# A change to a kernel

A Trainium2 kernel in raw Bass. Each change is traced through the code before it is run; then its result is given, and at the end why.

## The inputs

From the reference program:

~~~python
D_MODEL = 1024
BATCH = 1
SEQ = 1024
DEPTH = 1
HEAD_DIM = 64
FOX_HEADS = 8
SWA_HEADS = 8
SWA_KV_HEADS = 2
SWA_GROUP = SWA_HEADS // SWA_KV_HEADS
MIX_WIDTH = (FOX_HEADS + SWA_HEADS) * HEAD_DIM
Q_BLOCK = 128
WINDOW = 128
FOX_Q_W = FOX_HEADS * HEAD_DIM
FOX_K_W = FOX_HEADS * HEAD_DIM
FOX_V_W = FOX_HEADS * HEAD_DIM
FOX_F_W = FOX_HEADS
SWA_Q_W = SWA_HEADS * HEAD_DIM
SWA_K_W = SWA_KV_HEADS * HEAD_DIM
SWA_V_W = SWA_KV_HEADS * HEAD_DIM
IN_WIDTH = FOX_Q_W + FOX_K_W + FOX_V_W + FOX_F_W + SWA_Q_W + SWA_K_W + SWA_V_W
PEER_HEADS = 8
PEER_QUERY_DIM = 256
PEER_HALF = PEER_QUERY_DIM // 2
N_KEYS = 128
N_EXPERTS = N_KEYS * N_KEYS
PEER_TOPK = 16
PEER_CHUNK = 128
N_MOD = 6
RMS_EPS = 1e-6
NEG_INF = -1e30
kernel_name = "hymba_fox_swa_peer_block"
_drawn_inputs = setup_inputs
def setup_inputs(seed: int = 0) -> dict:
    key = jax.random.key(seed)
    ks = jax.random.split(key, 16)
    D = D_MODEL
    nrm = jax.random.normal
    f32 = jnp.float32
    return {
        "x": nrm(ks[0], (BATCH, SEQ, D), f32),
        "c": nrm(ks[1], (BATCH, D), f32),
        "w_ada": nrm(ks[2], (DEPTH, D, N_MOD * D), f32) * (0.5 * D ** -0.5),
        "b_ada": nrm(ks[3], (DEPTH, N_MOD * D), f32) * 0.1,
        "g_pre_mix": 1.0 + 0.05 * nrm(ks[4], (DEPTH, D), f32),
        "g_post_mix": 1.0 + 0.05 * nrm(ks[5], (DEPTH, D), f32),
        "g_pre_ffn": 1.0 + 0.05 * nrm(ks[6], (DEPTH, D), f32),
        "g_post_ffn": 1.0 + 0.05 * nrm(ks[7], (DEPTH, D), f32),
        "w_in": nrm(ks[8], (DEPTH, D, IN_WIDTH), f32) * D ** -0.5,
        "b_fgate": 3.0 + 0.5 * nrm(ks[9], (DEPTH, FOX_HEADS), f32),
        "swa_sinks": 0.5 * nrm(ks[10], (DEPTH, SWA_HEADS), f32),
        "w_out": nrm(ks[11], (DEPTH, MIX_WIDTH, D), f32) * MIX_WIDTH ** -0.5,
        "w_query": nrm(ks[12], (DEPTH, D, PEER_HEADS * PEER_QUERY_DIM), f32) * D ** -0.5,
        "sub_keys": nrm(ks[13], (DEPTH, PEER_HEADS, 2, N_KEYS, PEER_HALF), f32) * PEER_HALF ** -0.5,
        "w_u": nrm(ks[14], (DEPTH, N_EXPERTS, D), f32) * D ** -0.5,
        "w_v": nrm(ks[15], (DEPTH, N_EXPERTS, D), f32) * D ** -0.5,
    }
def setup_inputs(seed=0):
    import zlib
    import numpy as np
    out = dict(_drawn_inputs(seed))
    spreads = {}
    factors = {'g_post_ffn': 4.009}
    for name, (base, spread) in spreads.items():
        noise = np.random.default_rng([zlib.crc32(name.encode()), seed]).standard_normal(out[name].shape)
        drawn = base * np.exp(spread * noise) if base else spread * noise
        out[name] = __import__('jax').numpy.asarray(drawn.astype(out[name].dtype))
    for name, factor in factors.items():
        out[name] = (out[name] * factor).astype(out[name].dtype)
    return out
~~~

## The kernel

This version passes the check below. Parts that the changes do not touch are left out, as marked.

~~~python
from contextlib import ExitStack
import numpy as np
import concourse.bass as bass
from concourse import mybir
F32 = mybir.dt.float32
F16 = mybir.dt.float16
U32 = mybir.dt.uint32
ALU = mybir.AluOpType
ACT = mybir.ActivationFunctionType
AX_X = mybir.AxisListType.X
P = 128
BANK = 512
D = 1024
T = 1024
KD = D // P
# ... lines 16 to 18 left out
FOX_H, SWA_H, SWA_KV = 8, 8, 2
# ... lines 20 to 27 left out
V_W = (FOX_H + SWA_KV) * HD
PH = 8
NG = 2 * PH
NK = 128
TOPK = 16
SLOTS = PH * TOPK
N_EXP = NK * NK
NBLK = N_EXP // P
GT = 2
TD = T - GT * P
GQ = GT * SLOTS
GRING, GBATCH = 4, 16
PIECE = 64
N_PIECE = TD // PIECE
# ... lines 42 to 44 left out
SCALE = HD ** -0.5
S_H = 16.0
# ... lines 47 to 52 stand in the diff
    def ps(name, shape, dt=F32):
        return ctx.enter_context(nc.psum_tensor(name, shape, dt))
    def sem(name):
        s = ctx.enter_context(nc.semaphore(name))
        ctx.callback(nc.sync.sem_clear, s)
        return s
    return sb, ps, sem
# ... lines 60 to 63 left out
def behind(eng, sem, value):
    if not isinstance(value, int) or value > 0:
        eng.wait_ge(sem, value)
class Chain:
    def __init__(self, eng, sem, start=0, waited=None):
        self.eng, self.sem, self.n, self.start, self.waited = eng, sem, 0, start, waited
# ... lines 70 to 76 left out
def modulation(nc, dram, kept):
    SLICE = BANK
    NS = N_MOD * D // SLICE
    RING = 2
    with ExitStack() as ctx:
        sb, ps, sem = ctx_tools(nc, ctx)
# ... lines 83 to 95 left out
        def _(sp):
            sp.dma_start(c_raw[:, :], dram["c"].rearrange("b (p k) -> (b p) k", k=KD)).then_inc(small_in, 16)
            sp.dma_start(mod[:, :], dram["b_ada"][0:1, :].broadcast_to([P, N_MOD * D])).then_inc(small_in, 16)
            for i, name in enumerate(("g_pre_mix", "g_post_mix", "g_pre_ffn", "g_post_ffn")):
                sp.dma_start(gains[:, i, :], dram[name][0:1, :].broadcast_to([P, D])).then_inc(small_in, 16)
# ... lines 101 to 112 left out
        def _(pe):
            pe.wait_ge(wide_done, 1)
            with pe.Fori(0, NS // RING) as it:
                for n in range(RING):
                    pe.wait_ge(w_in[n], 16 * it + 16)
                    pe.wait_ge(slice_kept, it * RING + n + 1)
                    for k in range(KD):
                        mm = nc.tensor.matmul(out[n][:, :], c_wide[:, k, :], w[:, n, k, :],
# ... lines 121 to 143 left out
def norm_and_turn(nc, kept, tag, scale_row, shift_row, h_hi, h_lo, h_rows):
    x, ident = kept["x"], kept["ident"]
    with ExitStack() as ctx:
        sb, ps, sem = ctx_tools(nc, ctx)
# ... lines 148 to 150 left out
        turned = [ps(f"{tag}_ps{i}", [P, 2, BANK]) for i in range(2)]
# ... lines 152 to 197 left out
        def _(pe):
            for t in range(TT):
# ... lines 200 to 202 left out
                for k in range(KD):
                    tr = nc.tensor.transpose(turned[t % 2][:, k // 4, (k % 4) * P:(k % 4 + 1) * P],
                                             h[:, t % 2, k * P:(k + 1) * P], ident[:, :])
                tr.then_inc(h_turned_sem, 1)
def project_in(nc, dram, scratch, kept, h_hi, h_lo):
    DESCALE = 1.0 / (S_H * S_U)
    with ExitStack() as ctx:
        sb, ps, sem = ctx_tools(nc, ctx)
        RING = 2
# ... lines 212 to 227 left out
        made, taken, v_made, v_taken = sem("i_made"), sem("i_taken"), sem("i_vmade"), sem("i_vtaken")
# ... lines 229 to 358 left out
    ident, causal = kept["ident"], kept["causal"]
    with ExitStack() as ctx:
        sb, ps, sem = ctx_tools(nc, ctx)
# ... lines 362 to 367 left out
        turned = ps("fx_t", [P, 2 * BANK])
        mixed = [ps(f"fx_o{i}", [P, HD]) for i in range(2)]
        head_in = [sem(f"fx_in{i}") for i in range(2)]
        scored, masked, maxed, probed = (sem(f"fx_{n}") for n in ("scored", "masked", "maxed", "probed"))
        turn_made, turn_kept, mix_made, inv_made, mix_kept = (
            sem(f"fx_{n}") for n in ("turned", "tkept", "mixm", "invm", "mixk"))
# ... lines 374 to 490 left out
def swa_attention(nc, dram, scratch, kept):
    ident = kept["ident"]
    G = SWA_GROUP
    with ExitStack() as ctx:
        sb, ps, sem = ctx_tools(nc, ctx)
# ... lines 496 to 505 left out
        turned = ps("sw_t", [P, G, 2 * P])
        mixed = [ps(f"sw_o{i}", [P, G, HD]) for i in range(2)]
        load, scored, biased, tops, maxed, lessed, probed = (
            sem(f"sw_{n}") for n in ("load", "scored", "biased", "tops", "maxed", "lessed", "probed"))
        turn_made, turn_kept, mix_made, totaled, inv_made, mix_kept, stored = (
            sem(f"sw_{n}") for n in ("turned", "tkept", "mixm", "tot", "invm", "mixk", "stored"))
# ... lines 512 to 618 left out
def project_out(nc, dram, scratch, kept, y):
    ident = kept["ident"]
    with ExitStack() as ctx:
        sb, ps, sem = ctx_tools(nc, ctx)
# ... lines 623 to 626 left out
        turned = ps("wo_t", [P, 2 * BANK])
# ... lines 628 to 647 left out
        def _(pe):
            def turn(t):
# ... lines 650 to 652 left out
                for k in range(KD):
                    tr = nc.tensor.transpose(turned[:, k * P:(k + 1) * P], m[:, t % 2, k * P:(k + 1) * P], ident[:, :])
                tr.then_inc(turn_made, 1)
            turn(0)
            for t in range(TT):
# ... lines 658 to 662 left out
                for k in range(KD):
                    if t == 0:
                        pe.wait_ge(wlo_made, k + 1)
                    for a, wt, first, last in ((m_hi, w_hi, k == 0, False), (m_hi, w_lo, False, False),
                                               (m_lo, w_hi, False, k == KD - 1)):
                        for half in range(2):
                            cols = slice(half * BANK, (half + 1) * BANK)
                            mm = nc.tensor.matmul(acc[t % 2][:, cols], a[:, t % 2, k * P:(k + 1) * P], wt[:, k, cols],
# ... lines 671 to 702 left out
def add_normed(nc, tag, x, y, gate_row, eps, store_to):
    with ExitStack() as ctx:
        sb, ps, sem = ctx_tools(nc, ctx)
# ... lines 706 to 742 left out
def peer_queries(nc, dram, scratch, h_hi, h_lo):
    with ExitStack() as ctx:
        sb, ps, sem = ctx_tools(nc, ctx)
# ... lines 746 to 750 left out
        hi_made, lo_made, made, taken = sem("pq_hi"), sem("pq_lo"), sem("pq_made"), sem("pq_taken")
# ... lines 752 to 756 left out
        def _(sp):
            def turn(it):
                for s in range(2):
                    behind(sp, lo_made, it * 2 + s - 1)
                    sp.dma_start(w[:, s], w_view[:, :, bass.ds((it * 2 + s) * P, P)]).then_inc(w_in[s], 16)
            turns(sp, NP, turn)
        @block.scalar
        def _(act):
            def turn(it):
                for s in range(2):
                    act.wait_ge(w_in[s], 16 * it + 16)
                    behind(act, made, it * 2 + s - 1)
                    nc.scalar.activation(w_hi[:, s], w[:, s], ACT.Copy, scale=S_U).then_inc(hi_made, 1)
# ... lines 770 to 774 left out
                    nc.scalar.activation(rows[:, 1 - s, :], acc[1 - s][:, :], ACT.Copy, scale=1.0 / (S_H * S_U)) \
                        .then_inc(taken, 1)
# ... lines 777 to 779 left out
            nc.scalar.activation(rows[:, 1, :], acc[1][:, :], ACT.Copy, scale=1.0 / (S_H * S_U)).then_inc(taken, 1)
        @block.vector
        def _(dve):
            with dve.Fori(0, NP) as it:
                for s in range(2):
                    dve.wait_ge(hi_made, it * 2 + s + 1)
                    nc.vector.scalar_tensor_tensor(w_lo[:, s], w[:, s], S_U, w_hi[:, s],
                                                   ALU.mult, ALU.subtract).then_inc(lo_made, 1)
        @block.tensor
        def _(pe):
            def turn(it):
                for s in range(2):
                    pe.wait_ge(lo_made, it * 2 + s + 1)
                    behind(pe, taken, it * 2 + s - 1)
                    for c in range(KD):
                        for wt, h, first, last in ((w_hi, h_hi, c == 0, False), (w_hi, h_lo, False, False),
                                                   (w_lo, h_hi, False, c == KD - 1)):
                            for half in range(2):
                                cols = slice(half * BANK, (half + 1) * BANK)
                                mm = nc.tensor.matmul(acc[s][:, cols], wt[:, s, c, :], h[:, c, cols],
                                                      start=first, stop=last)
                    mm.then_inc(made, 1)
            turns(pe, NP, turn)
        @block.gpsimd
        def _(pool):
            with pool.Fori(0, NP) as it:
                for s in range(2):
                    pool.wait_ge(taken, it * 2 + s + 1)
                    pool.dma_start(scratch["pq"][:, bass.ds(it * 2 + s, 1), :].rearrange("p g t -> p (g t)"),
                                   rows[:, s, :]).then_inc(stored[s], 16)
            for s in range(2):
# ... lines 811 to 820 stand in the diff
    SUB = 4
    SUBS = GATE_TOK // SUB
# ... lines 823 to 828 stand in the diff
        keys_t = arena[:, 0, :].rearrange("p (g k) -> p g k", g=NG)
        q = [arena[:, 1 + i, :].rearrange("p (g k) -> p g k", g=NG) for i in range(2)]
        sc = [arena[:, 3 + i, :].rearrange("p (g k) -> p g k", g=NG) for i in range(2)]
        rest = arena[:, 5, :].rearrange("p (g k) -> p g k", g=NG)
        cand, cand_rest = (arena[:, 6 + i, :].rearrange("p (h a b) -> p h a b", h=PH, a=TOPK) for i in range(2))
        keys = sc[0]
        gates = [arena[:, 4 * i:4 * i + 4, :].rearrange("p a b -> p (a b)").rearrange("p (k t) -> p k t", k=NK)
                 for i in range(2)]
        val = sb("pk_val", [P, PH, 2, TOPK])
        idx, idx_f = sb("pk_idx", [P, PH, 2, TOPK], U32), sb("pk_idx_f", [P, PH, 2, TOPK])
# ... lines 839 to 851 stand in the diff
        hot_ps = ps("x_gate", [P, SUB * NK])
# ... lines 853 to 864 stand in the diff
            sem(f"g_{n}") for n in ("expert", "idx", "dotted", "kept", "gelu", "coef", "freed"))
        g_in = [sem(f"g_in{i}") for i in range(GRING)]
        block = ctx.enter_context(nc.Block())
        CHAIN = 17
        def pick_blocks(it, s):
            for b in range(PICK_B):
                j = s * PICK_B + b
# ... lines 872 to 894 stand in the diff
                        sp.dma_start(q[s], scratch["pq"][:, :, bass.ds((it * 2 + s + 2) * P, P)]).then_inc(q_in[s], 16)
            pick_turn(0)
            with sp.Fori(1, TT // 2 - 1) as it:
                pick_turn(it)
            pick_turn(TT // 2 - 1)
# ... lines 900 to 906 stand in the diff
                        sp.wait_ge(taken, it * (8 * SUBS) + (p + 1) * PIECE_STEPS * SUBS)
                        sp.dma_start(scratch["gates"][:, bass.ds(it * 2 + p, 1), :].rearrange("p a n -> p (a n)"),
                                     gates[p].rearrange("p k t -> p (k t)")).then_inc(gate_st[p], 16)
            with sp.Fori(0, GATE_STEPS // 8) as it:
                gate_turn(it)
# ... lines 912 to 919 stand in the diff
            rest_turn(REST_STEPS // 8 - 1, True)
            for s in range(2):
                sp.wait_ge(act_st[s], 16 * NBLK // 2)
# ... lines 923 to 936 stand in the diff
                for half in range(2):
                    cols = slice(GT * P + half * (TD // 2), GT * P + (half + 1) * (TD // 2))
                    for c in range(KD):
                        nc.tensor.matmul(score[half][:, :], u_hi[:, s, c, :], h_hi[:, c, cols], start=(c == 0), stop=False)
                        nc.tensor.matmul(score[half][:, :], u_hi[:, s, c, :], h_lo[:, c, cols], start=False, stop=False)
                        mm = nc.tensor.matmul(score[half][:, :], u_lo[:, s, c, :], h_hi[:, c, cols],
                                              start=False, stop=(c == KD - 1))
                    mm.then_inc(scored, 1)
            def sub_scores(r, s, part_):
                behind(pe, sub_kept, 2 * r + part_)
                for g in range(NG // 2):
                    gg = part_ * (NG // 2) + g
                    mm = nc.tensor.matmul(sub[:, g, :], q[s][:, gg, :], keys_t[:, gg, :], start=True, stop=True)
                mm.then_inc(sub_made, 1)
            def turn_slots(r):
                pe.wait_ge(slot_made, r + 1)
                behind(pe, slot_kept, r)
                for n in range(3):
                    tr = nc.tensor.transpose(turned[:, n * P:(n + 1) * P], found[:, n, :], ident[:, :])
                tr.then_inc(slot_turned, 1)
            pe.wait_ge(load, 16)
            for part_ in range(2):
                if part_:
                    pe.wait_ge(keys_kept, 1)
                for g in range(NG // 2):
                    tr = nc.tensor.transpose(sub[:, g, :], keys[:, part_ * (NG // 2) + g, :], ident[:, :])
                tr.then_inc(keys_turned, 1)
            pe.wait_ge(keys_kept, 2)
# ... lines 965 to 971 stand in the diff
                    for b, n, half, k in pick_blocks(it, s):
                        if b in (0, 2) and not (last and s == 1):
# ... lines 974 to 980 stand in the diff
            pick_turn(0)
            with pe.Fori(1, TT // 2 - 1) as it:
                pick_turn(it)
            pick_turn(TT // 2 - 1, True)
            turn_slots(TT - 1)
            pe.wait_ge(slot_kept, TT)
# ... lines 987 to 1020 stand in the diff
                    act.wait_ge(scored, 2 * n + (hf + 1))
                    nc.scalar.activation(act_g[:, s, hf * (TD // 2):(hf + 1) * (TD // 2)], score[hf][:, :],
                                         ACT.Gelu_apprx_tanh, scale=1.0 / (S_H * S_U)).then_inc(gelued, 1)
            def keep_sub(r, s, part_):
                act.wait_ge(sub_made, 2 * r + part_ + 1)
                behind(act, slot_made, r - 1)
                nc.scalar.copy(sc[s][:, part_ * (NG // 2):(part_ + 1) * (NG // 2), :], sub[:, :, :]) \
                    .then_inc(sub_kept, 1)
            for part_ in range(2):
                act.wait_ge(keys_turned, part_ + 1)
# ... lines 1031 to 1042 stand in the diff
                            act.wait_ge(shifted, r + 1)
                            nc.scalar.activation(expo[:, :, :], expo[:, :, :], ACT.Exp).then_inc(expd, 1)
                        gelu(n, half, k)
            pick_turn(0)
            with act.Fori(1, TT // 2 - 1) as it:
                pick_turn(it)
            pick_turn(TT // 2 - 1, True)
# ... lines 1050 to 1073 stand in the diff
            act.wait_ge(dots_kept, NBLK // 8 - TT * PICK_B // 8)
            nc.scalar.activation(dots[:, :], dots[:, :], ACT.Gelu_apprx_tanh).then_inc(dots_gelu, 1)
        @block.gpsimd
        def _(pool):
            for r in range(TT):
                pool.wait_ge(matched, r + 1)
                nc.gpsimd.tensor_tensor(cand_rest[:, :, :, :], cand_rest[:, :, :, :],
                                        idx_f[:, :, 1, None, :].broadcast_to([P, PH, TOPK, TOPK]), ALU.mult) \
                    .then_inc(pooled, 1)
            pool.wait_ge(expert_made, 2)
            def gather_turn(it):
                nc.gpsimd.tensor_copy(row_idx[:, 0, :], expert[:, bass.ds(it * GBATCH, GBATCH)]).then_inc(idx_copied, 1)
                pool.wait_ge(idx_copied, it + 1)
                for j in range(GBATCH):
                    behind(pool, dotted, it * GBATCH + j - GRING + 1)
                    pool.sem_inc(freed, 1)
                    nc.gpsimd.indirect_dma_start(g_row[:, j % GRING, :], None, dram["w_u"][0],
                                                 bass.IndirectOffsetOnAxis(row_idx[:, 0, j:j + 1], 0)) \
                        .then_inc(g_in[j % GRING], 16)
                pool.wait_ge(g_in[GRING - 1], it * (16 * GBATCH // GRING) + 16 * GBATCH // GRING)
            turns(pool, GQ // GBATCH, gather_turn)
# ... lines 1095 to 1103 stand in the diff
                dve.wait_ge(g_in[j % GRING], landed)
                behind(dve, dotted, q_ - 1)
                nc.vector.tensor_tensor_reduce(junk[:, j % 2, :], g_row[:, j % GRING, :], h_rows[:, tile, :], 1.0, 0.0,
                                               ALU.mult, ALU.add, dots_now[:, j:j + 1]).then_inc(dotted, 1)
# ... lines 1108 to 1119 stand in the diff
                    dve.sem_inc(waited, 1)
# ... lines 1121 to 1127 stand in the diff
                    ch.wait_alone(op)
# ... lines 1129 to 1135 stand in the diff
                    nc.vector.tensor_copy(idx_f[:, :, :, :], idx[:, :, :, :])
                    ch.wait_alone(nc.vector.tensor_tensor(cand[:, :, :, :],
                                                          val[:, :, 0, :, None].broadcast_to([P, PH, TOPK, TOPK]),
                                                          val[:, :, 1, None, :].broadcast_to([P, PH, TOPK, TOPK]),
                                                          ALU.add))
                    c = cand[:, :, :, :].rearrange("p h a b -> p h (a b)")
                    cr = cand_rest[:, :, :, :].rearrange("p h a b -> p h (a b)")
# ... lines 1143 to 1149 stand in the diff
                    ch.wait_alone(op)
# ... lines 1151 to 1162 stand in the diff
                    nc.vector.tensor_copy(part[:, :, :, :], part_i[:, :, :, :]).then_inc(parted, 1)
                    dve.wait_ge(parted, r + 1)
                    nc.vector.tensor_tensor(
                        cand_rest[:, :, :, :].rearrange("p h a b -> p (h a) b"),
                        part[:, 1].rearrange("p h k -> p (h k)")[:, :, None].broadcast_to([P, SLOTS, TOPK]),
                        iota[:, None, 0:TOPK].broadcast_to([P, SLOTS, TOPK]), ALU.is_equal).then_inc(matched, 1)
                    ch.wait(nc.vector.tensor_tensor(
                        cand[:, :, :, :].rearrange("p h a b -> p (h a) b"),
                        part[:, 0].rearrange("p h k -> p (h k)")[:, :, None].broadcast_to([P, SLOTS, TOPK]),
# ... lines 1172 to 1186 stand in the diff
                    op.then_inc(slot_made, 1)
                    dve.wait_ge(slot_made, r + 1)
                    if isinstance(it, int) and it == 0:
                        cols = slice(s * SLOTS, (s + 1) * SLOTS)
                        nc.vector.tensor_copy(g_gate[:, cols], found[:, 2, :])
                        nc.vector.scalar_tensor_tensor(expert[:, cols], found[:, 0, :], float(NK), found[:, 1, :],
                                                       ALU.mult, ALU.add).then_inc(expert_made, 1)
                        dve.wait_ge(expert_made, s + 1)
                    if not (s == 0 and isinstance(it, int) and it == 0):
                        keep_slots(r - 1)
                    assert ch.n <= CHAIN
# ... lines 1198 to 1205 stand in the diff
            pick(TT // 2 - 1, True)
            keep_slots(TT - 1)
            dve.wait_ge(slot_kept, TT)
# ... lines 1209 to 1224 stand in the diff
                            dot(it * (8 * GATE_DOTS) + e, it * (16 * 8 * GATE_DOTS // GRING) + 16 * (e // GRING + 1), e, 0, it)
                keep_dots(it * (8 * GATE_DOTS), 8 * GATE_DOTS)
            turns(dve, GATE_STEPS // 8, gate_turn)
            Q0 = GATE_STEPS * GATE_DOTS
            def rest_turn(it, tile, last):
# ... lines 1230 to 1244 stand in the diff
            dve.wait_ge(dots_gelu, 1)
            nc.vector.scalar_tensor_tensor(coef[:, :], dots[:, :], S_A * S_V, g_gate[:, :], ALU.mult, ALU.mult) \
                .then_inc(coefs, 1)
            dve.wait_ge(coefs, 1)
def peer_outputs(nc, dram, scratch, coef, expert, y):
# ... lines 1250 to 1255 left out
    with ExitStack() as ctx:
        sb, ps, sem = ctx_tools(nc, ctx)
        v_raw = sb("xv_raw", [P, 2, D])
        v_hi, v_lo = sb("xv_hi", [P, 2, NB, D], F16), sb("xv_lo", [P, 2, NB, D], F16)
        gate = sb("xv_gate", [P, 2, N_PIECE, 2, PIECE])
# ... lines 1261 to 1270 left out
        g_in = [sem(f"gv_in{i}") for i in range(GRING)]
        block = ctx.enter_context(nc.Block())
        @block.sync
        def _(sp):
            def turn(it):
                for k in range(TURN):
                    n, s = it * TURN + k, k % 2
                    behind(sp, vlo_made, n - 1)
                    sp.dma_start(v_raw[:, s, :], dram["w_v"][0, bass.ds(n * P, P), :]).then_inc(v_in[s], 16)
# ... lines 1280 to 1289 left out
        def _(pool):
            def turn(it):
                nc.gpsimd.tensor_copy(row_idx[:, :], expert[:, bass.ds(it * GBATCH, GBATCH)]).then_inc(idx_copied, 1)
# ... lines 1293 to 1323 left out
        def _(pe):
            def turn(it):
                for par in range(2):
# ... lines 1327 to 1329 left out
                    for t in range(TT - GT):
# ... lines 1331 to 1334 left out
                        for b in range(NB):
                            for a, v, first, last in ((a_hi, v_hi, b == 0, False), (a_hi, v_lo, False, False),
                                                      (a_lo, v_hi, False, b == NB - 1)):
                                for half in range(2):
                                    mm = nc.tensor.matmul(out[2 * (tile % 4) + half][:, :], a[:, par, b, rows],
# ... lines 1340 to 1345 left out
        def _(dve):
            def add(g, par, j):
                t, half = j // 2, j % 2
                cols = slice(half * BANK, (half + 1) * BANK)
# ... lines 1350 to 1391 left out
def build(nc, dram, out):
    scratch = {
        "qk_fox": nc.dram_tensor("qk_fox", [2 * FOX_H, AUG, T], F32, kind="Internal").ap(),
        "qk_swa": nc.dram_tensor("qk_swa", [SWA_H + SWA_KV, HD, T], F32, kind="Internal").ap(),
        "v": nc.dram_tensor("v_all", [T, V_W], F32, kind="Internal").ap(),
        "mix": nc.dram_tensor("mix", [T, D], F32, kind="Internal").ap(),
        "x_mid": nc.dram_tensor("x_mid", [T, D], F32, kind="Internal").ap(),
        "pq": nc.dram_tensor("pq", [P, NG, T], F32, kind="Internal").ap(),
        "acts": nc.dram_tensor("acts", [NBLK, P, TD], F32, kind="Internal").ap(),
        "gates": nc.dram_tensor("gates", [NK, N_PIECE, NK * PIECE], F32, kind="Internal").ap(),
    }
    x_rows = dram["x"][0]
    with ExitStack() as ctx:
        sb, ps, sem = ctx_tools(nc, ctx)
        ident, iota = sb("ident", [P, P]), sb("iota", [P, P])
# ... lines 1407 to 1478 left out
~~~

## The check

Each version is built for the chip and then run in the instruction-level simulator with its race detector on. The run must end, and the outputs must be finite and agree with the reference within bounds. A version can fail by a data race, a semaphore race, a deadlock, NaN or inf, wrong values, a read of memory that it has not written, or a refusal by the build. The simulator fills memory that was never written with NaN and refuses most reads of bytes that still belong to an earlier tile.

## Change 1, to the kernel above

~~~diff
--- before.py
+++ after.py
@@ -47,6 +47,7 @@
 S_U = 64.0
 S_A = 64.0
 S_V = 64.0
+S_G = 1024.0
 def ctx_tools(nc, ctx):
     def sb(name, shape, dt=F32):
         return ctx.enter_context(nc.sbuf_tensor(name, shape, dt))
@@ -811,10 +812,10 @@
                 pool.wait_ge(stored[s], 16 * NP)
 def peer_scores(nc, dram, scratch, kept, h_hi, h_lo, h_rows, coef, expert):
     ident, iota = kept["ident"], kept["iota"]
-    PICK_B = 5
+    PICK_B = 6
     GATE_STEPS, GATE_TOK = 48, TD // 48
     REST_STEPS = NBLK - TT * PICK_B - GATE_STEPS
-    GATE_DOTS, REST_DOTS = 2, 4
+    GATE_DOTS, REST_DOTS = 2, 5
     N0_GATE, N0_REST = TT * PICK_B, TT * PICK_B + GATE_STEPS
     assert GATE_STEPS * GATE_DOTS + REST_STEPS * REST_DOTS == GQ
     PIECE_STEPS = PIECE // GATE_TOK
@@ -823,6 +824,7 @@
     with ExitStack() as ctx:
         sb, ps, sem = ctx_tools(nc, ctx)
         u_raw = sb("xu_raw", [P, 2, D])
+        raw_hi, raw_lo = sb("xu_rhi", [P, 2, D], F16), sb("xu_rlo", [P, 2, D], F16)
         u_hi, u_lo = sb("xu_hi", [P, 2, KD, P], F16), sb("xu_lo", [P, 2, KD, P], F16)
         act_g = sb("x_act", [P, 2, TD])
         arena = sb("x_arena", [P, 8, NG * NK])
@@ -839,13 +841,15 @@
         best, best_i = sb("pk_best", [P, PH, TOPK]), sb("pk_best_i", [P, PH, TOPK], U32)
         part_i, part = sb("pk_part_i", [P, 2, PH, TOPK], U32), sb("pk_part", [P, 2, PH, TOPK])
         found, expo, norm = sb("pk_found", [P, 3, SLOTS]), sb("pk_exp", [P, PH, TOPK]), sb("pk_norm", [P, 2, PH])
-        slot = sb("slot_t", [P, 3, T])
-        second, first = sb("pg_second", [P, 2 * SUB, NK]), sb("pg_first", [P, 2 * SUB, NK])
+        slot = sb("slot_t", [P, 4, T])
+        gate_hi = sb("slot_ghi", [P, P], F16)
+        iota_half, ident_half = sb("iota_half", [P, NK], F16), sb("ident_half", [P, P], F16)
+        second, first = sb("pg_second", [P, 2 * SUB, NK], F16), sb("pg_first", [P, 2 * SUB, 2, NK], F16)
         g_gate, dots = sb("g_gate", [P, GQ]), sb("g_dots", [P, GQ])
         row_idx = sb("g_idx", [P, 2, GBATCH], U32)
         dots_now = sb("g_now", [P, 8 * REST_DOTS])
         g_row, junk = sb("g_row", [P, GRING, D]), sb("g_junk", [P, 2, D])
-        u_turned = ps("xu_t", [P, KD, P])
+        u_turned_hi, u_turned_lo = ps("xu_thi", [P, KD, P], F16), ps("xu_tlo", [P, KD, P], F16)
         score = [ps(f"x_s{i}", [P, TD // 2]) for i in range(2)]
         sub = ps("x_sub", [P, NG // 2, NK])
         turned = ps("x_turned", [P, 4 * P])
@@ -853,12 +857,14 @@
         gate_ps = [hot_ps, turned]
         u_in = [sem(f"xu_in{i}") for i in range(2)]
         act_st = [sem(f"x_ast{i}") for i in range(2)]
-        u_turn, uhi_made, ulo_made, scored, gelued = (sem(f"x_{n}") for n in ("ut", "uhi", "ulo", "sc", "ge"))
+        rhi_made, rlo_made, u_turn, uhi_made, ulo_made, scored, gelued, halves = (
+            sem(f"x_{n}") for n in ("rhi", "rlo", "ut", "uhi", "ulo", "sc", "ge", "halves"))
         load, keys_turned, keys_kept = sem("pk_ld"), sem("pk_kt"), sem("pk_kk")
         q_in = [sem(f"pk_q{i}") for i in range(2)]
         sub_made, sub_kept, chain, shifted, expd, slot_made, slot_turned, slot_kept, waited = (
             sem(f"pk_{n}") for n in ("sub", "sck", "step", "shift", "expd", "sm", "st", "sk", "waited"))
         parted, matched, pooled = sem("pk_parted"), sem("pk_matched"), sem("pk_pooled")
+        gate_split = sem("pk_gs")
         hot, made, taken = sem("pg_hot"), sem("pg_made"), sem("pg_taken")
         gate_st = [sem(f"pg_st{i}") for i in range(2)]
         expert_made, idx_copied, dotted, dots_kept, dots_gelu, coefs, freed = (
@@ -872,23 +878,23 @@
                 yield b, it * (2 * PICK_B) + j, it * PICK_B + j // 2, j % 2
         @block.sync
         def _(sp):
-            def load_u(n, half, s):
-                if not isinstance(n, int) or n >= 2:
-                    sp.wait_ge(u_turn, n - 1)
+            def load_u(n, s):
+                behind(sp, rlo_made, n - 1)
                 sp.dma_start(u_raw[:, s, :], dram["w_u"][0, bass.ds(n * P, P), :]).then_inc(u_in[s], 16)
             def store_act(n, s):
                 sp.wait_ge(gelued, 2 * n + 2)
                 sp.dma_start(scratch["acts"][bass.ds(n, 1)].rearrange("a p t -> (a p) t"), act_g[:, s, :]) \
                     .then_inc(act_st[s], 16)
             sp.dma_start(keys, dram["sub_keys"][0].rearrange("h c k d -> k (h c) d")).then_inc(load, 16)
-            load_u(0, 0, 0)
-            load_u(1, 0, 1)
+            for n in range(2):
+                load_u(n, n)
             for s in range(2):
                 sp.dma_start(q[s], scratch["pq"][:, :, s * P:(s + 1) * P]).then_inc(q_in[s], 16)
+            load_u(2, 0)
             def pick_turn(it):
                 for s in range(2):
                     for b, n, half, k in pick_blocks(it, s):
-                        load_u(n + 2, half + 1, k)
+                        load_u(n + 3, 1 - k)
                         store_act(n, k)
                     if not (isinstance(it, int) and it == TT // 2 - 1):
                         sp.wait_ge(sub_made, 4 * it + 2 * s + 2)
@@ -900,7 +906,7 @@
             def gate_turn(it):
                 for j in range(8):
                     n = it * 8 + (N0_GATE + j)
-                    load_u(n + 2, 0, j % 2)
+                    load_u(n + 3, 1 - j % 2)
                     store_act(n, j % 2)
                     if j % PIECE_STEPS == PIECE_STEPS - 1:
                         p = j // PIECE_STEPS
@@ -912,8 +918,8 @@
             def rest_turn(it, last):
                 for j in range(8):
                     n = it * 8 + (N0_REST + j)
-                    if not (last and j >= 6):
-                        load_u(n + 2, 0, j % 2)
+                    if not (last and j >= 5):
+                        load_u(n + 3, 1 - j % 2)
                     store_act(n, j % 2)
             with sp.Fori(0, REST_STEPS // 8 - 1) as it:
                 rest_turn(it, False)
@@ -923,14 +929,16 @@
                 sp.wait_ge(gate_st[s], 16 * N_PIECE // 2)
         @block.tensor
         def _(pe):
-            def turn_u(n, half, s):
-                pe.wait_ge(u_in[s], 16 * half + 16)
-                if not isinstance(n, int) or n >= 1:
-                    pe.wait_ge(ulo_made, n)
-                for c in range(KD):
-                    tr = nc.tensor.transpose(u_turned[:, c, :], u_raw[:, s, c * P:(c + 1) * P], ident[:, :])
+            def turn_u(n, s):
+                pe.wait_ge(rlo_made, n + 1)
+                behind(pe, uhi_made, n)
+                behind(pe, ulo_made, n)
+                for raw, turned_ in ((raw_hi, u_turned_hi), (raw_lo, u_turned_lo)):
+                    for c in range(KD):
+                        tr = nc.tensor.transpose(turned_[:, c, :], raw[:, s, c * P:(c + 1) * P], ident_half[:, :])
                 tr.then_inc(u_turn, 1)
             def scores(n, s):
+                pe.wait_ge(uhi_made, n + 1)
                 pe.wait_ge(ulo_made, n + 1)
                 if not isinstance(n, int) or n >= 1:
                     pe.wait_ge(gelued, 2 * n)
@@ -965,7 +973,8 @@
             pe.wait_ge(q_in[0], 16)
             for part_ in range(2):
                 sub_scores(0, 0, part_)
-            turn_u(0, 0, 0)
+            pe.wait_ge(halves, 2)
+            turn_u(0, 0)
             def pick_turn(it, last=False):
                 for s in range(2):
                     r = it * 2 + s
@@ -974,7 +983,7 @@
                             if b == 0:
                                 pe.wait_ge(q_in[1 - s], 16 * it + (16 if s == 0 else 32))
                             sub_scores(r + 1, 1 - s, b // 2)
-                        turn_u(n + 1, half + k, 1 - k)
+                        turn_u(n + 1, 1 - k)
                         scores(n, k)
                         if b == 2 and not (s == 0 and isinstance(it, int) and it == 0):
                             turn_slots(r - 1)
@@ -987,34 +996,38 @@
             def gate_turn(it):
                 for j in range(8):
                     n = it * 8 + (N0_GATE + j)
-                    half = it * 4 + (N0_GATE + j) // 2
-                    turn_u(n + 1, half + j % 2, 1 - j % 2)
+                    turn_u(n + 1, 1 - j % 2)
                     scores(n, j % 2)
                     for i in range(SUBS):
                         m = it * (8 * SUBS) + j * SUBS + i
                         pe.wait_ge(hot, m + 1)
                         behind(pe, taken, m - 1)
                         for t in range(SUB):
-                            mm = nc.tensor.matmul(gate_ps[i % 2][:, t * NK:(t + 1) * NK], second[:, (i % 2) * SUB + t, :],
-                                                  first[:, (i % 2) * SUB + t, :], start=True, stop=True)
+                            at = (i % 2) * SUB + t
+                            for hf in range(2):
+                                mm = nc.tensor.matmul(gate_ps[i % 2][:, t * NK:(t + 1) * NK], second[:, at, :],
+                                                      first[:, at, hf, :], start=(hf == 0), stop=(hf == 1))
                         mm.then_inc(made, 1)
             turns(pe, GATE_STEPS // 8, gate_turn)
             def rest_turn(it, last):
                 for j in range(8):
                     n = it * 8 + (N0_REST + j)
                     if not (last and j == 7):
-                        turn_u(n + 1, it * 4 + (N0_REST + j) // 2 + j % 2, 1 - j % 2)
+                        turn_u(n + 1, 1 - j % 2)
                     scores(n, j % 2)
             with pe.Fori(0, REST_STEPS // 8 - 1) as it:
                 rest_turn(it, False)
             rest_turn(REST_STEPS // 8 - 1, True)
         @block.scalar
         def _(act):
-            def split_u(n, s):
+            def split_u(n, half, s):
+                act.wait_ge(u_in[s], 16 * half + 16)
+                behind(act, u_turn, n - 1)
+                nc.scalar.activation(raw_hi[:, s, :], u_raw[:, s, :], ACT.Copy, scale=S_U).then_inc(rhi_made, 1)
+            def keep_u(n, s):
                 act.wait_ge(u_turn, n + 1)
-                if not isinstance(n, int) or n >= 2:
-                    act.wait_ge(scored, 2 * n - 2)
-                nc.scalar.activation(u_hi[:, s], u_turned[:, :, :], ACT.Copy, scale=S_U).then_inc(uhi_made, 1)
+                behind(act, scored, 2 * n - 2)
+                nc.scalar.copy(u_hi[:, s], u_turned_hi[:, :, :]).then_inc(uhi_made, 1)
             def gelu(n, half, s):
                 behind(act, act_st[s], half * 16)
                 for hf in range(2):
@@ -1031,12 +1044,15 @@
                 nc.scalar.copy(keys_t[:, part_ * (NG // 2):(part_ + 1) * (NG // 2), :], sub[:, :, :]).then_inc(keys_kept, 1)
             for part_ in range(2):
                 keep_sub(0, 0, part_)
-            split_u(0, 0)
+            split_u(0, 0, 0)
+            split_u(1, 0, 1)
+            keep_u(0, 0)
             def pick_turn(it, last=False):
                 for s in range(2):
                     r = it * 2 + s
                     for b, n, half, k in pick_blocks(it, s):
-                        split_u(n + 1, 1 - k)
+                        keep_u(n + 1, 1 - k)
+                        split_u(n + 2, half + 1, k)
                         if b in (0, 2) and not (last and s == 1):
                             keep_sub(r + 1, 1 - s, b // 2)
                         if b == 4:
@@ -1050,24 +1066,28 @@
             act.wait_ge(slot_kept, TT)
             def gate_turn(it):
                 for j in range(8):
-                    n = it * 8 + (N0_GATE + j)
-                    split_u(n + 1, 1 - j % 2)
-                    gelu(n, it * 4 + (N0_GATE + j) // 2, j % 2)
+                    n, half = it * 8 + (N0_GATE + j), it * 4 + (N0_GATE + j) // 2
+                    keep_u(n + 1, 1 - j % 2)
+                    split_u(n + 2, half + 1, j % 2)
+                    gelu(n, half, j % 2)
                     p = j // PIECE_STEPS
                     if j % PIECE_STEPS == 0:
                         behind(act, gate_st[p], it * 16)
                     for i in range(SUBS):
                         act.wait_ge(made, it * (8 * SUBS) + (j * SUBS + i + 1))
                         t = (j % PIECE_STEPS) * GATE_TOK + i * SUB
-                        nc.scalar.copy(gates[p][:, :, t:t + SUB].rearrange("p a t -> p t a"),
-                                       gate_ps[i % 2][:, :].rearrange("p (t a) -> p t a", t=SUB)).then_inc(taken, 1)
+                        nc.scalar.activation(gates[p][:, :, t:t + SUB].rearrange("p a t -> p t a"),
+                                             gate_ps[i % 2][:, :].rearrange("p (t a) -> p t a", t=SUB), ACT.Copy,
+                                             scale=1.0 / S_G).then_inc(taken, 1)
             turns(act, GATE_STEPS // 8, gate_turn)
             def rest_turn(it, last):
                 for j in range(8):
-                    n = it * 8 + (N0_REST + j)
+                    n, half = it * 8 + (N0_REST + j), it * 4 + (N0_REST + j) // 2
                     if not (last and j == 7):
-                        split_u(n + 1, 1 - j % 2)
-                    gelu(n, it * 4 + (N0_REST + j) // 2, j % 2)
+                        keep_u(n + 1, 1 - j % 2)
+                    if not (last and j >= 6):
+                        split_u(n + 2, half + 1, j % 2)
+                    gelu(n, half, j % 2)
             with act.Fori(0, REST_STEPS // 8 - 1) as it:
                 rest_turn(it, False)
             rest_turn(REST_STEPS // 8 - 1, True)
@@ -1095,9 +1115,13 @@
         @block.vector
         def _(dve):
             def split_u(n, s):
-                dve.wait_ge(uhi_made, n + 1)
-                nc.vector.scalar_tensor_tensor(u_lo[:, s], u_turned[:, :, :], S_U, u_hi[:, s],
-                                               ALU.mult, ALU.subtract).then_inc(ulo_made, 1)
+                dve.wait_ge(rhi_made, n + 1)
+                nc.vector.scalar_tensor_tensor(raw_lo[:, s, :], u_raw[:, s, :], S_U, raw_hi[:, s, :],
+                                               ALU.mult, ALU.subtract).then_inc(rlo_made, 1)
+            def keep_u(n, s):
+                dve.wait_ge(u_turn, n + 1)
+                behind(dve, scored, 2 * n - 2)
+                nc.vector.tensor_copy(u_lo[:, s], u_turned_lo[:, :, :]).then_inc(ulo_made, 1)
             def dot(q_, landed, j, tile, turn_):
                 if j == 0:
                     behind(dve, dots_kept, turn_)
@@ -1108,12 +1132,20 @@
             def keep_dots(q0, count):
                 dve.wait_ge(dotted, q0 + count)
                 nc.vector.tensor_copy(dots[:, bass.ds(q0, count)], dots_now[:, 0:count]).then_inc(dots_kept, 1)
+            nc.vector.tensor_copy(iota_half[:, :], iota[:, :]).then_inc(halves, 1)
+            nc.vector.tensor_copy(ident_half[:, :], ident[:, :]).then_inc(halves, 1)
             split_u(0, 0)
+            split_u(1, 1)
+            keep_u(0, 0)
             def pick(it, last=False):
                 for s in range(2):
                     r = it * 2 + s
                     ch = Chain(dve, chain, r * CHAIN, waited)
-                    blocks = {b: (n + 1, 1 - k) for b, n, half, k in pick_blocks(it, s)}
+                    blocks = {b: (n, k) for b, n, half, k in pick_blocks(it, s)}
+                    def next_u(b):
+                        n, k = blocks[b]
+                        keep_u(n + 1, 1 - k)
+                        split_u(n + 2, k)
                     v = val[:, :, :, :].rearrange("p h c k -> p (h c) k")
                     ix = idx[:, :, :, :].rearrange("p h c k -> p (h c) k")
                     dve.wait_ge(sub_kept, 2 * r + 2)
@@ -1121,7 +1153,7 @@
                     for g in range(NG):
                         op = nc.vector.max(v[:, g, 0:8], sc[s][:, g, :])
                     ch.wait_alone(op)
-                    split_u(*blocks[0])
+                    next_u(0)
                     for g in range(NG):
                         nc.vector.max_index(ix[:, g, 0:8], v[:, g, 0:8], sc[s][:, g, :])
                         op = nc.vector.match_replace(rest[:, g, :], v[:, g, 0:8], sc[s][:, g, :], TAKEN)
@@ -1129,7 +1161,7 @@
                     for g in range(NG):
                         op = nc.vector.max(v[:, g, 8:16], rest[:, g, :])
                     ch.wait_alone(op)
-                    split_u(*blocks[1])
+                    next_u(1)
                     for g in range(NG):
                         op = nc.vector.max_index(ix[:, g, 8:16], v[:, g, 8:16], rest[:, g, :])
                     ch.wait_alone(op)
@@ -1143,7 +1175,7 @@
                     for h in range(PH):
                         op = nc.vector.max(best[:, h, 0:8], c[:, h, :])
                     ch.wait_alone(op)
-                    split_u(*blocks[2])
+                    next_u(2)
                     for h in range(PH):
                         nc.vector.max_index(best_i[:, h, 0:8], best[:, h, 0:8], c[:, h, :])
                         op = nc.vector.match_replace(cr[:, h, :], best[:, h, 0:8], c[:, h, :], TAKEN)
@@ -1151,12 +1183,12 @@
                     for h in range(PH):
                         op = nc.vector.max(best[:, h, 8:16], cr[:, h, :])
                     ch.wait_alone(op)
+                    next_u(3)
                     for h in range(PH):
                         nc.vector.max_index(best_i[:, h, 8:16], best[:, h, 8:16], cr[:, h, :])
                     nc.vector.tensor_tensor(expo[:, :, :], best[:, :, :],
                                             best[:, :, 0:1].broadcast_to([P, PH, TOPK]), ALU.subtract) \
                         .then_inc(shifted, 1)
-                    split_u(*blocks[3])
                     dve.wait_ge(shifted, r + 1)
                     nc.vector.tensor_scalar(part_i[:, 0], best_i[:, :, :], 4, None, ALU.logical_shift_right)
                     ch.wait(nc.vector.tensor_scalar(part_i[:, 1], best_i[:, :, :], TOPK - 1, None, ALU.bitwise_and))
@@ -1172,15 +1204,16 @@
                         iota[:, None, 0:TOPK].broadcast_to([P, SLOTS, TOPK]), ALU.is_equal))
                     ch.wait(nc.vector.tensor_tensor(cand[:, :, :, :], cand[:, :, :, :],
                                                     idx_f[:, :, 0, None, :].broadcast_to([P, PH, TOPK, TOPK]), ALU.mult))
+                    next_u(4)
                     behind(dve, slot_turned, r)
                     nc.vector.tensor_reduce(found[:, 0, :], cand[:, :, :, :].rearrange("p h a b -> p (h a) b"),
                                             AX_X, ALU.add)
                     dve.wait_ge(expd, r + 1)
                     ch.wait(nc.vector.tensor_reduce(norm[:, 0, :], expo[:, :, :], AX_X, ALU.add))
                     ch.wait(nc.vector.reciprocal(norm[:, 1, :], norm[:, 0, :]))
-                    gate_now = nc.vector.tensor_tensor(found[:, 2, :].rearrange("p (h k) -> p h k", h=PH), expo[:, :, :],
-                                                       norm[:, 1, :, None].broadcast_to([P, PH, TOPK]), ALU.mult)
-                    split_u(*blocks[4])
+                    nc.vector.tensor_tensor(found[:, 2, :].rearrange("p (h k) -> p h k", h=PH), expo[:, :, :],
+                                            norm[:, 1, :, None].broadcast_to([P, PH, TOPK]), ALU.mult)
+                    next_u(5)
                     dve.wait_ge(pooled, r + 1)
                     op = nc.vector.tensor_reduce(found[:, 1, :], cand_rest[:, :, :, :].rearrange("p h a b -> p (h a) b"),
                                                  AX_X, ALU.add)
@@ -1198,8 +1231,13 @@
                     dve.sem_inc(chain, CHAIN - ch.n)
             def keep_slots(r):
                 dve.wait_ge(slot_turned, r + 1)
-                nc.vector.tensor_copy(slot[:, :, bass.ds(r * P, P)],
-                                      turned[:, 0:3 * P].rearrange("p (n t) -> p n t", n=3)).then_inc(slot_kept, 1)
+                cols, gate = bass.ds(r * P, P), turned[:, 2 * P:3 * P]
+                nc.vector.tensor_copy(slot[:, 0:2, cols], turned[:, 0:2 * P].rearrange("p (n t) -> p n t", n=2))
+                nc.vector.tensor_scalar(gate_hi[:, :], gate, S_G, None, ALU.mult).then_inc(gate_split, 1)
+                dve.wait_ge(gate_split, r + 1)
+                nc.vector.tensor_copy(slot[:, 2, cols], gate_hi[:, :])
+                nc.vector.scalar_tensor_tensor(slot[:, 3, cols], gate, S_G, gate_hi[:, :], ALU.mult, ALU.subtract) \
+                    .then_inc(slot_kept, 1)
             pick(0)
             with dve.Fori(1, TT // 2 - 1) as it:
                 pick(it)
@@ -1209,16 +1247,19 @@
             def gate_turn(it):
                 for j in range(8):
                     n = it * 8 + (N0_GATE + j)
-                    split_u(n + 1, 1 - j % 2)
+                    keep_u(n + 1, 1 - j % 2)
+                    split_u(n + 2, j % 2)
                     for i in range(SUBS):
                         m = it * (8 * SUBS) + (j * SUBS + i)
                         behind(dve, made, m - 1)
                         for t in range(SUB):
                             tok = bass.ds(it * (8 * GATE_TOK) + (GT * P + j * GATE_TOK + i * SUB + t), 1)
                             at = (i % 2) * SUB + t
-                            nc.vector.tensor_scalar(second[:, at, :], iota[:, :], slot[:, 1, tok], None, ALU.is_equal)
-                            op = nc.vector.tensor_scalar(first[:, at, :], iota[:, :], slot[:, 0, tok], slot[:, 2, tok],
-                                                         ALU.is_equal, ALU.mult)
+                            nc.vector.tensor_scalar(second[:, at, :], iota_half[:, :], slot[:, 1, tok], None,
+                                                    ALU.is_equal)
+                            for hf in range(2):
+                                op = nc.vector.tensor_scalar(first[:, at, hf, :], iota_half[:, :], slot[:, 0, tok],
+                                                             slot[:, 2 + hf, tok], ALU.is_equal, ALU.mult)
                         op.then_inc(hot, 1)
                         if i % 2 == 1:
                             e = j * GATE_DOTS + i // 2
@@ -1230,15 +1271,18 @@
                 for j in range(8):
                     n = it * 8 + (N0_REST + j)
                     if not (last and j == 7):
-                        split_u(n + 1, 1 - j % 2)
+                        keep_u(n + 1, 1 - j % 2)
+                    if not (last and j >= 6):
+                        split_u(n + 2, j % 2)
                     for i in range(REST_DOTS):
                         e = j * REST_DOTS + i
                         dot(it * (8 * REST_DOTS) + (Q0 + e),
-                            it * (16 * 8 * REST_DOTS // GRING) + 16 * ((Q0 + e) // GRING + 1), e, tile,
+                            it * (16 * 8 * REST_DOTS // GRING) + 16 * ((Q0 + e) // GRING + 1), e,
+                            (Q0 + e) // SLOTS if tile is None else tile,
                             it + GATE_STEPS // 8)
                 keep_dots(it * (8 * REST_DOTS) + Q0, 8 * REST_DOTS)
-            rest_turn(0, 0, False)
-            assert Q0 + 8 * REST_DOTS == SLOTS
+            rest_turn(0, None, False)
+            assert GT == 2 and Q0 < SLOTS <= Q0 + 8 * REST_DOTS
             with dve.Fori(1, REST_STEPS // 8 - 1) as it:
                 rest_turn(it, 1, False)
             rest_turn(REST_STEPS // 8 - 1, 1, True)
~~~

### Trace

1. Hunks in order.
 - `S_G = 1024.0` is added.
 - `PICK_B` goes 5→6 and `REST_DOTS` 4→5.
 - SBUF: `raw_hi/raw_lo`, `gate_hi`, `iota_half`, `ident_half` are new. `slot` grows to 4 planes, and `second`/`first` become F16, `first` with a hi/lo axis.
 - PSUM: `u_turned` becomes two F16 tiles.
 - Semaphores: `rhi_made`, `rlo_made`, `halves`, `gate_split` are new.
 - SP: `load_u` is prefetched three blocks ahead.
 - PE: `turn_u` transposes F16 halves, and the gate matmuls run in hi/lo pairs.
 - ACT and DVE: `split_u` works on raw rows before the turn, and `keep_u` evacuates after it. Gates are descaled by `1/S_G`.
 - DVE: `next_u` placement, `keep_slots`, one-hots and rest dots change.

2. Constants. TT=8, NBLK=128, TD=768. Pick covers 48 blocks, gate 48, rest 128-48-48=32. The assert gives 48·2+32·5=256=GQ, so it holds. GATE_TOK=16, SUBS=4, PIECE_STEPS=4. Q0=96, and 96<128<=136 satisfies the new assert. The ACT wait on `dots_kept` is 16-6=10; DVE makes 6 gate turns and 4 rest turns, so 10 is met exactly.

3. PSUM space. Each turned half is 1024 F16 = 2048 bytes, one bank. Scores take 2 banks, `sub` 4096 bytes is 2, `turned` 1 and `hot_ps` 1. The sum is 8 of 8. The two halves lie in different banks, so ACT reading hi while DVE reads lo cannot collide.

4. SBUF growth: 8192 for the raw halves, 4096 for `slot`, 768 for the small tiles, 32 for `dots_now`, minus 2048 for `second`. That is about 11 KB. The printed tiles of this function come to about 155 KB. `h_hi`/`h_lo` and some other kept tiles are declared in lines left out, so the total cannot be formed.

5. Are F16 transposes legal? The input, `ident_half` and output are all F16. The Trainium skill's PSUM page says a transpose writes the input dtype uncast, and that 2-byte elements go in pairs filling words. Each output run is 128 elements at a 256-byte offset, so every pair is aligned. Such a transpose clears the bank's bits, but nothing accumulates in these banks. Legal.

6. Who fills `ident_half` before PE reads it? DVE increments `halves` twice, and PE has `pe.wait_ge(halves, 2)` before `turn_u(0, 0)`. DVE's own later read of `iota_half` comes after it has waited on `u_turn`, which follows that PE wait. Ordered.

7. Is `u_raw` overwritten early? `load_u(n, s)` waits `rlo_made >= n-1`, so blocks up to n-2 are split. The `raw_lo` write of a block waits `rhi_made`, so ACT's read is done as well. For n=2 the wait is 1; at the first pick trip load 3 goes to slot 1 and waits 2. Slot parity is `1 - k` for n+3, which is right. The last load, in the final rest turn, is at n=120+j with j<=4, giving block 127.

8. ACT's `split_u(n + 2, half + 1, k)` waits u_in >= 16(half+2). Block n+2 is the (half+2)th load of slot k. At n=0 that is 32, the load of block 2. `behind(act, u_turn, n + 1)` means block n has been turned, so `raw_hi` slot k is free. For `raw_lo`, DVE's preceding `keep_u(n+1)` waits `u_turn >= n+2`, which also covers block n. No race.

9. PSUM reuse in `turn_u(n + 1)`: it waits rlo >= n+2 and uhi, ulo >= n+1, so block n has been evacuated by both engines. `u_hi`/`u_lo` slot 1-k is rewritten after scored >= 2n, meaning block n-1 is scored. `scores(n)` waits uhi and ulo >= n+1. Each count matches.

10. Could the new order deadlock in a pick turn? In the prelude, ACT splits 0 and 1, and DVE follows. PE turns 0, then both keep 0. SP's load 2 waits rlo>=1, and the q loads are already issued, so PE's `sub_scores` can run.
 For b=4, ACT issues `keep_u(n+1)`, which needs PE's turn, which needs rlo n+2 from `next_u(3)`. That call now stands before `shifted`, and its own needs are met by `next_u(2)`. ACT issues split n+2 before `act.wait_ge(shifted, r + 1)`, so DVE's `next_u(4)` can finish before `dve.wait_ge(expd, r + 1)`. Then `next_u(5)` needs the b=5 ACT pair, after `gelu` at b=4, which needs ulo n+1 from `next_u(3)`. The `turn_slots(r-1)` call at b=2 needs only `next_u(1)`, so `behind(dve, slot_turned, r)` after `next_u(4)` is reachable. No cycle.

11. Gate turn: PE turns n+1 and scores n before waiting on `hot`. DVE's `keep_u(n+1)` needs that turn and block n-1 scored, which PE does before it, and its `split_u(n+2)` needs ACT's split, issued before ACT waits on `made`. ACT finishes step j-1 from `hot` values already issued. SP loaded n+2 one step earlier, before its `taken` wait. Progress holds.

12. Accumulation of the gate pair: for each t, hf=0 has start, clearing the whole bank's bits, and hf=1 follows at once on the same columns. The next t's start clears bits of a finished group only, and data stay. `taken >= m-1` protects the bank, `made >= m-1` the operands.

13. Values: gate·1024 is at most 1024, inside F16. hi is exact, and lo is the remainder rounded. Iota 0..127 is exact in F16. The two pointer scalars are both F32. ACT's `scale=1.0 / S_G` restores the size, so `scratch["gates"]` keeps its meaning.

14. `keep_slots`: `gate_hi` is read after a `gate_split` wait. `scalar_tensor_tensor` has one PSUM input. Is `gate_hi` rewritten while still being read? PE's `turn_slots(r)` waits `slot_kept >= r`, and DVE then waits `slot_turned`, so the prior reads are finished, even for the back-to-back r=6 and r=7. `slot` is read after `slot_kept >= TT`.

15. Rest dots: 40 per turn, divisible by 4, so e%4 is the ring slot, and landed = 160·it+16((96+e)//4+1) agrees. In turn 0 the tile is (96+e)//128, switching at e=32. `dots_now` holds 40. `gate_now` is dropped and no printed line uses it.

16. Weighing: no count, parity or order fails. The riskiest access is `raw_lo`'s overwrite against PE's transpose, closed by `dve.wait_ge(u_turn, n + 1)` in the `keep_u` just ahead. What remains is the unsummed SBUF total and the hidden `Chain` limit. A pass is forecast.

Verdict before the run: it passes the check (chance of passing: 86 in 100).

### Result

The version passed the check.

## Why change 1 passed

A near version deadlocked:

~~~text
DeadlockException: Deadlock detected!
simulate(): machine quiescent with 58 timeline(s) still parked — deadlock:
  core 0 I-11768: parked on SemWait { wait: SyncWait { sync_type: semaphore, id: 214, ant_name: Some("pk_sub"), wait_mode: sem_ge_imm, wait_value: Some(1), wait_reg: None }, receive_overhead_ns: 8 }
  core 0 I-13198: parked on SemWait { wait: SyncWait { sync_type: semaphore, id: 224, ant_name: Some("pk_matched"), wait_mode: sem_ge_imm, wait_value: Some(1), wait_reg: None }, receive_overhead_ns: 35 }
[cut]
~~~

From that version to this one:

~~~diff
--- before.py
+++ after.py
@@ -887,8 +887,9 @@
                     .then_inc(act_st[s], 16)
             sp.dma_start(keys, dram["sub_keys"][0].rearrange("h c k d -> k (h c) d")).then_inc(load, 16)
-            for n in range(3):
-                load_u(n, n % 2)
+            for n in range(2):
+                load_u(n, n)
             for s in range(2):
                 sp.dma_start(q[s], scratch["pq"][:, :, s * P:(s + 1) * P]).then_inc(q_in[s], 16)
+            load_u(2, 0)
             def pick_turn(it):
                 for s in range(2):
~~~

The likeliest break is SP's start-up order. `load_u(2, 0)` waits `rlo_made >= 1`, so SP issues nothing behind it until DVE has split block 0. That split waits `rhi_made >= 1`, and ACT issues its own `split_u(0, 0, 0)` only after both `keep_sub(0, 0, part_)` calls. These wait `sub_made`, which PE raises in `sub_scores(0, 0, part_)` after `pe.wait_ge(q_in[0], 16)`. The version that passed issues both `q` loads before `load_u(2, 0)`, so PE's wait can be met and the chain runs.

The near version's `for n in range(3)` put that blocking load ahead of the `q` loads, closing a ring: SP on `rlo_made`, DVE on `rhi_made`, ACT on `sub_made`, PE on `q_in[0]`, back to SP. The message shows a wait on `pk_sub` for 1, which fits `keep_sub`, likely on ACT. The wait on `pk_matched` for 1 fits Pool, downstream of DVE. The printed part names no wait on `rlo_made`, `rhi_made` or `q_in[0]`, so the SP, DVE and PE links are read from the code.

The rule comes from the code: a wait in an engine's stream holds back what that engine issues later. Later trips use the same three-ahead distance with matching counts.

On a chip. No chip run of this version is shown, and a pass in the simulator leaves that open.

The trace in hindsight. Step 10 decided it: "the q loads are already issued, so PE's `sub_scores` can run" names the order that the near version lacks. One phrase there is false: `turn_slots(r-1)` "needs only `next_u(1)`". It also waits `slot_made >= r` and `slot_kept >= r-1`; both come from earlier rounds, so the conclusion stands. The other counts recompute: 8 PSUM banks, about 11 KB of growth, a wait of 10 on `dots_kept`, block 127 as the last load. Step 4 left the SBUF total open, since it needs left-out lines; the pass settles it for this build. Step 16 is wrong to call the `Chain` limit hidden: `CHAIN = 17` and `assert ch.n <= CHAIN` are printed, only `Chain`'s methods are left out, and the change adds no `ch` wait.

To carry over. When a prefetch is deepened so that a start-up load gains a wait, follow that wait through every engine and check that no load it needs is issued later on the same queue.
